# A change to a kernel

A Trainium2 kernel in Tile. Each change is traced through the code before it is run; then its result is given, and at the end why.

## The inputs

From the reference program:

~~~python
D_MODEL = 2048
BATCH = 1
SEQ = 256
DEPTH = 2
HEAD_DIM = 128
MIX_WIDTH = 2048
Q_BLOCK = 128
ROPE_THETA = 10000.0
EPS = 1e-6
MASKED = -1e30
FORCED = 1e9
NSA_HEADS = 8
NSA_KV_GROUPS = 2
NSA_CMP_LEN = 32
NSA_CMP_STRIDE = 16
NSA_CMP_HIDDEN = 256
NSA_SEL_LEN = 64
NSA_SEL_TOPN = 16
NSA_WINDOW = 512
DIFF_HEADS = 4
DIFF_QK_DIM = 64
DIFF_V_DIM = 128
DSA_HEADS = 12
DSA_KV_HEADS = 4
IDX_HEADS = 16
IDX_DIM = 64
DSA_TOPK_MAX = 256
MEM_HEADS = 4
MEM_LEN = 256
EVEN_SPLITS = (
    NSA_HEADS * HEAD_DIM,
    6 * NSA_KV_GROUPS * HEAD_DIM,
    NSA_HEADS * 3,
    NSA_HEADS * HEAD_DIM,
    DIFF_HEADS * 2 * DIFF_QK_DIM,
    DIFF_HEADS * 2 * DIFF_QK_DIM,
    DIFF_HEADS * DIFF_V_DIM,
    DIFF_HEADS * DIFF_V_DIM,
    MEM_HEADS * HEAD_DIM,
    MEM_HEADS * HEAD_DIM,
)
EVEN_IN = sum(EVEN_SPLITS)
ODD_IN = sum(ODD_SPLITS)
N_GROUPS = 4
GROUP_WIDTH = D_MODEL // N_GROUPS
HEAD_DIM_2 = 64
N_HEADS = GROUP_WIDTH // HEAD_DIM_2
RET_CHUNK = 128
HGRN_CHUNK = 32
def setup_inputs(seed=0):
    out = dict(first_inputs(seed))
    for name, value in second_inputs(seed + 1).items():
        if name != "x":
            out[name + "_2"] = value
    return out
def setup_inputs(seed=0):
    import zlib
    import numpy as np
    out = dict(_drawn_inputs(seed))
    spreads = {}
    factors = {'mem_norm_gain': 8.0,
     'mem_qk_gain': 6.76,
     'nsa_qk_gain': 4.892,
     'diff_qk_gain': 2.739,
     'diff_lambda': 3.585,
     'diff_subln_gain': 3.161,
     'dsa_qk_gain': 7.308,
     'mlstm_conv_b_2': 17.848,
     'mlstm_i_bias_2': 8.0,
     'rwkv_k_k_2': 64.0,
     'rwkv_ln_b_2': 13.369,
     'norm_post_mix_2': 2.727,
     'norm_post_ffn_2': 3.017,
     'hgrn_lb_logits_2': 4.503,
     'hgrn_norm_w_2': 4.988,
     'mlstm_norm_w_2': 7.411,
     'rwkv_w_up_2': 4.309,
     'rwkv_k_a_2': 4.41,
     'rwkv_ln_w_2': 5.288}
    for name, (base, spread) in spreads.items():
        noise = np.random.default_rng([zlib.crc32(name.encode()), seed]).standard_normal(out[name].shape)
        drawn = base * np.exp(spread * noise) if base else spread * noise
        out[name] = jnp.asarray(drawn.astype(out[name].dtype))
    for name, factor in factors.items():
        out[name] = (out[name] * factor).astype(out[name].dtype)
    return out
~~~

## The kernel

This version passes the check below. Parts that the changes do not touch are left out, as marked.

~~~python
import math
from contextlib import ExitStack, contextmanager
import numpy as np
import concourse.bacc as bacc
import concourse.bass as bass
import concourse.tile as tile
from concourse import bass_utils, mybir
FT = mybir.dt.float32
FR = mybir.dt.float32r
BF = mybir.dt.bfloat16
I32 = mybir.dt.int32
AF = mybir.ActivationFunctionType
OP = mybir.AluOpType
AX = mybir.AxisListType
PSUM = bass.MemoryType.PSUM
P = 128
T = 256
D = 2048
EPS = 1e-6
BIG = -1e30
def rope_tables(pos, half):
    inv = 10000.0 ** (-np.arange(half, dtype=np.float64) / half)
    ang = pos.astype(np.float64)[:, None] * inv[None, :]
    c, s = np.cos(ang).astype(np.float32), np.sin(ang).astype(np.float32)
    return np.concatenate([c, c], 1), np.concatenate([-s, s], 1)
def by_token(a):
    return np.ascontiguousarray(a.reshape(2, P, -1).transpose(1, 0, 2)).reshape(P, -1)
class Slab:
    def __init__(self):
        self.parts, self.at, self.n = [], {}, 0
    def add(self, name, a):
        a = np.asarray(a)
        if a.shape[0] < P:
            a = np.concatenate([a, np.zeros((P - a.shape[0], a.shape[1]), a.dtype)], 0)
        self.at[name] = (self.n, a.shape[1])
        self.parts.append(a.astype(np.float32, copy=False))
        self.n += a.shape[1]
    def array(self):
        return np.ascontiguousarray(np.concatenate(self.parts, 1))
def const0():
    s = Slab()
    i = np.arange(P)
    s.add("ones", np.ones((P, P)))
    s.add("pair", i[:, None] // 64 == i[None, :] // 64)
    c, sn = rope_tables(np.arange(T), 32)
    s.add("cos64", by_token(c))
    s.add("sin64", by_token(sn))
    for n, v in (("eps", EPS), ("one", 1.0), ("log1024", 10 * math.log(2.0))):
        s.add(n, np.full((P, 1), v))
    return s
# ... lines 51 to 80 left out
def decay_table():
    lg = np.log1p(-np.exp2(-5.0 - np.arange(8, dtype=np.float32))).astype(np.float32)
    rel = np.arange(T)[None, :] - np.arange(P)[:, None]
    d = np.exp(lg[:, None, None] * np.maximum(rel, 0).astype(np.float32)[None]) * (rel >= 0)
    return np.ascontiguousarray(d.transpose(1, 0, 2).astype(np.float32).reshape(P, -1))
SHARED = dict(X=4, xt=8, yt=4, wraw=3, whi=3, wlo=3, rows=3, ss=2, R=1, diag=1, tmp=2, etmp=1, tok=2, y=2, small=14, esmall=12, col=2)
FIRST = dict(g4=10, soft=3, softT=3, mk=2, mv=2, tq=1, k1=3, vc=1, w2=1, grow=1, kcT=1, hT=1, sc=2, gate=2, wi=2,
             pick=2, lam=1, lamv=1)
SECOND = dict(r2=16, g2=12, r1=4, a3=2, vf=2, mx=1, lora=1, nmu=1, mid=4, st=1, rtab=2, gate=3, den=2)
BANKS1 = dict(m=(0, 1, 2, 3), t=(5, 6), e=(4,), x=(5, 6), o=(7,))
BANKS_MIX = dict(m=(0, 1, 2), t=(3, 4), r=(3, 4), x=(5, 6), o=(7,))
BANKS_FFN = dict(m=(0, 1, 2, 3, 4, 5), t=(6, 7), x=(6, 7))
class Later:
    def __init__(self, make):
        self.make, self.made = make, {}
    def __getitem__(self, i):
        if i not in self.made:
            self.made[i] = self.make(i)
        return self.made[i]
def halves(x):
    return [x[:, m] for m in range(2)]
class Emitter:
    def __init__(self, tc, st, a, gains):
        self.tc, self.nc, self.a = tc, tc.nc, a
        self.sp = st.enter_context(tc.tile_pool(name="sp", bufs=1))
        self.ps = st.enter_context(tc.tile_pool(name="ps", bufs=1, space=PSUM))
        self.alias, self.banks = {}, {}
        self.dp = st.enter_context(tc.tile_pool(name="dp", bufs=2, space=bass.MemoryType.DRAM))
        self.at, self.tags = {}, {}
        self.side = iter(())
        self.load_slab(self.sp, "gains", gains)
        w = self.small(1)
        self.nc.vector.memset(w, 0.0)
        self.nc.scalar.activation(w, w, AF.Exp)
    def load_slab(self, pool, name, slab):
        tl = pool.tile([P, slab.n], FT, name=name)
        self.nc.sync.dma_start(tl, self.a[name])
        for k, (o, n) in slab.at.items():
            self.at[k] = tl[:, o : o + n]
    def scope(self, st, name, tags):
        self.lp, self.tags = st.enter_context(self.tc.tile_pool(name=name, bufs=1)), tags
    def c(self, name):
        return self.at[name]
    @contextmanager
    def using(self, **alias):
        old, self.alias = self.alias, {**self.alias, **alias}
        yield
        self.alias = old
    def on_the_way(self):
        return self.using(x="e", tmp="etmp", small="esmall")
    def t(self, shape, tag, dt=FT):
        tag = self.alias.get(tag, tag)
        pool, n = (self.lp, self.tags[tag]) if tag in self.tags else (self.sp, SHARED[tag])
        return pool.tile(shape, dt, tag=tag, bufs=n, name=tag)
    def phase(self, **banks):
        self.banks, self.turn = banks, {k: 0 for k in banks}
    def bank(self, use="x"):
        use = self.alias.get(use, use)
        use = use if use in self.banks else "x"
        b = self.banks[use][self.turn[use] % len(self.banks[use])]
        self.turn[use] += 1
        return self.ps.tile([P, 512], FT, tag=f"b{b}", name=f"b{b}")
    def small(self, n, tag="small"):
        return self.t([P, 16], tag)[:, :n]
    def weights(self, src, j, n):
        nc = self.nc
        raw = self.t([P, 1024], "wraw")[:, : j * n].rearrange("p (j c) -> p j c", j=j)
        hi = self.t([P, 1024], "whi", FR)[:, : j * n].rearrange("p (j c) -> p j c", j=j)
        lo = self.t([P, 1024], "wlo", FR)[:, : j * n].rearrange("p (j c) -> p j c", j=j)
        nc.sync.dma_start(raw, src.rearrange("(j p) c -> p j c", p=P))
        nc.scalar.copy(hi, raw)
        nc.vector.tensor_sub(lo, raw, hi.bitcast(FT))
        return hi, lo
    def mm3(self, out, l, r, start, stop, **kw):
        for i, (x, y) in enumerate(((0, 0), (0, 1), (1, 0))):
            self.nc.tensor.matmul(out, l[x], r[y], start=start and i == 0, stop=stop and i == 2, **kw)
    def by_tokens(self, xg, w, c0, n):
        out = [self.bank("m") for _ in range(2)]
        j = min(16, 1 << int(math.log2(1024 // n)))
        for k in range(0, 16, j):
            wt = self.weights(w[k * P : (k + j) * P, c0 : c0 + n], j, n)
            for i in range(j):
                kt = k + i
                for m in range(2):
                    x = self.x_part(xg, kt, slice(m * P, m * P + P))
                    self.mm3(out[m][:, :n], x, [q[:, i] for q in wt], kt == 0, kt == 15)
            next(self.side, None)
        return [o[:, :n] for o in out]
# ... lines 169 to 182 left out
    def by_channels1(self, xg, w, c0, n):
        out = self.bank("m")[:n, :T]
        wt = None
        j = 8
        for kt in range(16):
            if kt % j == 0:
                wt = self.weights(w[kt * P : (kt + j) * P, c0 : c0 + n], j, n)
            self.mm3(out, [q[:, kt % j] for q in wt], self.x_part(xg, kt), kt == 0, kt == 15)
        return out
    def turned_back(self, xg, w, c0, n):
        p = self.t([P, 512], "tok")[:n, :T]
        self.nc.scalar.copy(p, self.by_channels1(xg, w, c0, n))
        ps = self.bank()
        res = [ps[:, m * P : m * P + n] for m in range(2)]
        self.transposes(res, [p[:, m * P : m * P + P] for m in range(2)])
        return res
    def group_block(self, yg, w, k0, cb):
        ps = [self.bank("m") for _ in range(2)]
        for k in range(0, 4, 2):
            wt = self.weights(w[k0 + k * P : k0 + (k + 2) * P, cb * 512 : cb * 512 + 512], 2, 512)
            for i in range(2):
                for m in range(2):
                    self.mm3(ps[m], [q[:, k + i, m * P : m * P + P] for q in yg],
                             [q[:, i] for q in wt], k + i == 0, k + i == 3)
        return ps
    def out_group(self, yg, w, k0, dst, first):
        for cb in range(4):
            ps = self.group_block(yg, w, k0, cb)
            for m in range(2):
                if first:
                    self.nc.scalar.copy(dst[cb][m], ps[m])
                else:
                    self.nc.vector.tensor_add(dst[cb][m], ps[m], dst[cb][m])
    def pair(self, tag="xt"):
        return [self.t([P, 4, T], tag, FR) for _ in range(2)]
    def split(self, dst, src, scale=None):
        nc = self.nc
        hi, lo = dst
        if scale is None:
            nc.scalar.copy(hi, src)
            nc.vector.tensor_sub(lo, src, hi.bitcast(FT))
        else:
            nc.scalar.activation(hi, src, AF.Identity, scale=scale)
            nc.vector.scalar_tensor_tensor(lo, src, scale, hi.bitcast(FT), OP.mult, OP.subtract)
    def transposes(self, out, srcs):
        for o, s in zip(out, srcs):
            n = s.shape[0]
            self.nc.tensor.transpose(o, s, self.c("ident")[:n, :n])
    def x_pairs(self, X, gain, tag="xt", apart=0):
        pairs = Later(lambda g: self.pair(tag))
        def put(kt, rows, ps):
            self.split([q[:, kt % 4, rows] for q in pairs[kt // 4]], ps, gain[:, kt : kt + 1])
        def one(gm):
            g, m = gm
            ps = self.bank("t").rearrange("p (a b) -> p a b", a=4)
            for i in range(4):
                self.transposes([ps[:, i]], [X[g][m][:, i * P : i * P + P]])
            for i in range(4):
                put(4 * g + i, slice(m * P, m * P + P), ps[:, i])
# ... lines 242 to 258 left out
    def x_part(self, xg, kt, rows=slice(None)):
        g = kt // 4
        if isinstance(xg, Later) and kt % 4 == 0:
            xg[g], xg[min(g + 1, 3)]
        return [q[:, kt % 4, rows] for q in xg[g]]
    def row_scale_of(self, X):
        rows = Later(lambda i: self.row_scale(self.squares(X)))
        return Later(lambda n: rows[0][n])
    def squares(self, X, tag="ss"):
        ss = self.t([P, 2, 4], tag)
        for g in range(4):
            for m in range(2):
                junk = self.t([P, 512], "tmp")
                self.nc.scalar.activation(junk, X[g][m], AF.Square, accum_out=ss[:, m, g : g + 1])
        return ss
    def rsqrt(self, out, v, tmp, by=None):
        nc = self.nc
        y = out.bitcast(I32)
        nc.vector.tensor_scalar(y, v.bitcast(I32), 1, None, OP.logical_shift_right)
        nc.vector.tensor_scalar(y, y, -1, 0x5F3759DF, OP.mult, OP.add)
        nc.vector.tensor_scalar(v, v, -0.5, None, OP.mult)
        for _ in range(3):
            nc.vector.tensor_mul(tmp, out, out)
            nc.vector.tensor_mul(tmp, tmp, v)
            nc.vector.scalar_tensor_tensor(out, tmp, 1.5, out, OP.add, OP.mult)
        if by is not None:
            nc.vector.tensor_scalar(out, out, by, None, OP.mult)
    def row_scale(self, ss):
        nc = self.nc
        st = self.t([P, 7, 2], "rows")
        nc.vector.tensor_reduce(st[:, 5], ss, AX.X, OP.add)
        nc.vector.tensor_scalar(st[:, 5], st[:, 5], 1.0 / D, EPS, OP.mult, OP.add)
        self.rsqrt(st[:, 0], st[:, 5], st[:, 6])
        nc.vector.tensor_scalar(st[:, 1], st[:, 0], -1.0, None, OP.mult)
        nc.vector.tensor_mul(st[:, 2], st[:, 0], st[:, 0])
        nc.vector.tensor_scalar(st[:, 3], st[:, 2], 1.0 / 128, None, OP.mult)
        nc.vector.tensor_scalar(st[:, 4], st[:, 2], 1.0 / 64, None, OP.mult)
        return {n: st[:, i] for i, n in enumerate(("r", "-r", "rr", "rr128", "rr64"))}
    def spread_rows(self, r):
        nc = self.nc
        ps = self.bank()
        for m in range(2):
            d = self.t([P, P], "diag")
            nc.vector.tensor_scalar(d, self.c("ident"), r[:, m : m + 1], None, OP.mult)
            nc.tensor.matmul(ps[:, m * P : m * P + P], self.c("ones"), d, start=True, stop=True)
        R = self.t([P, T], "R")
        nc.scalar.copy(R, ps[:, :T])
        return R
    def head_scale(self, src, nh, dh, rows=None, m=0, n=P, eps=EPS):
        nc = self.nc
        sq = self.t([P, 512], "tmp")[:n, : nh * dh]
        nc.scalar.activation(sq, src, AF.Square)
        f, v, t = (self.small(nh)[:n] for _ in range(3))
        nc.vector.tensor_reduce(v, sq.rearrange("p (h d) -> p h d", h=nh), AX.X, OP.add)
        nc.vector.tensor_scalar(v, v, rows[f"rr{dh}"][:, m : m + 1] if rows else 1.0 / dh, eps, OP.mult, OP.add)
        self.rsqrt(f, v, t, rows["r"][:, m : m + 1] if rows else None)
        return f
    def gain_tables(self, tag, gain, cos, sin, dh, into=None):
        nc = self.nc
        n = cos.shape[1] // dh
        ab = self.t([P, 2, n, dh], tag) if into is None else into
        a, b = ab[:, 0], ab[:, 1]
        c3, s3 = (q.rearrange("p (m d) -> p m d", m=n) for q in (cos, sin))
        for m in range(n):
            nc.vector.tensor_mul(a[:, m], c3[:, m], gain)
            nc.vector.tensor_mul(
                b[:, m].rearrange("p (x y) -> p x y", x=2), s3[:, m].rearrange("p (x y) -> p x y", x=2),
                gain.rearrange("p (x y) -> p x y", x=2)[:, ::-1])
        return a, b
    def rope(self, dst, src, ct, st, nh, dh):
        nc = self.nc
        n = src.shape[0]
        tmp = self.t([P, 512], "tmp")[:n, : nh * dh]
        s3 = src.rearrange("p (h d) -> p h d", h=nh)
        half = dh // 2
        nc.vector.tensor_mul(dst.rearrange("p (h d) -> p h d", h=nh), s3, ct.unsqueeze(1).to_broadcast([n, nh, dh]))
        nc.vector.tensor_mul(
            tmp.rearrange("p (h x d) -> p h x d", h=nh, x=2),
            src.rearrange("p (h x d) -> p h x d", h=nh, x=2)[:, :, ::-1],
            st.rearrange("p (x d) -> p x d", x=2).unsqueeze(1).to_broadcast([n, nh, 2, half]))
        nc.vector.tensor_add(dst, dst, tmp)
    def soft(self, items, nk, fs):
        nc = self.nc
        n = len(items)
        ps = self.bank()[:, : n * nk]
        for i, (l, r, masks) in enumerate(items):
            o = i * nk
            for x, (ml, mr, mc) in enumerate(masks):
                w = mr.shape[1]
                nc.tensor.matmul(ps[:, o + mc : o + mc + w], ml, mr, start=x == 0, stop=False, skip_group_check=True)
            nc.tensor.matmul(ps[:, o : o + nk], l, r, start=not masks, stop=True, skip_group_check=True)
        ps3 = ps.rearrange("p (h k) -> p h k", h=n)
# ... lines 351 to 358 left out
    def turned(self, pt, nk):
        n = pt.shape[1]
        k = nk // P
        ps = self.bank()[:, : n * nk].rearrange("p (h k t) -> p h k t", h=n, k=k)
        for i in range(n):
            for j in range(k):
                self.transposes([ps[:, i, j]], [pt[:, i, j * P : j * P + P]])
        tt = self.t([P, 512], "softT")[:, : n * nk].rearrange("p (h k t) -> p h k t", h=n, k=k)
        self.nc.scalar.copy(tt, ps)
        return tt
    def values(self, out, tt, i, vs):
        k = tt.shape[2]
        for j in range(k):
            self.nc.tensor.matmul(out, tt[:, i, j], vs[j], start=j == 0, stop=j == k - 1)
    def y_turn(self, yg, m, y, scale=None):
        ps = self.bank().rearrange("p (a b) -> p a b", a=4)
        for j in range(4):
            self.transposes([ps[:, j]], [y[:, j * P : j * P + P]])
        if scale is None or scale.shape[1] == 1:
            self.split([q[:, :, m * P : m * P + P] for q in yg], ps, scale)
        else:
            for j in range(4):
                self.split([q[:, j, m * P : m * P + P] for q in yg], ps[:, j], scale[:, j : j + 1])
    def reci(self, src, n, by=None):
        nc = self.nc
        o = self.small(n)
        nc.vector.reciprocal(o, src)
        if by is not None:
            nc.vector.tensor_mul(o, o, by)
        return o
    def load_rows(self, src, tag):
        def make(g):
            x = self.t([P, 2, 512], tag)
            self.nc.sync.dma_start(x, src[:, g * 512 : g * 512 + 512].rearrange("(m p) c -> p m c", p=P))
            return halves(x)
        return Later(make)
    def mem_keys(self):
        nc = self.nc
        M = self.load_rows(self.a["mem"], "X")
        mg = self.x_pairs(M, self.c("gainm"), "g4")
        rows = self.row_scale_of(M)
        res = []
        for l in range(2):
# ... lines 402 to 404 left out
            if l == 0:
# ... lines 406 to 408 left out
                self.identb = self.lp.tile([P, P], BF, name="identb")
                nc.vector.tensor_copy(self.identb, self.c("ident"))
                self.futureb = self.lp.tile([P, P], BF, name="futureb")
# ... lines 412 to 425 left out
    def gate_rows(self, xg, w, c0, rows):
        ps = self.by_tokens(xg, w, c0, 512)
        z = self.t([P, 2, 512], "g4")
        for m in range(2):
            self.nc.scalar.activation(z[:, m], ps[m], AF.Silu, scale=rows["r"][:, m : m + 1])
        return [z[:, m] for m in range(2)]
# ... lines 432 to 435 left out
        ps = self.by_tokens(xg, w, cq, 512)
# ... lines 437 to 445 left out
    def mem_attention(self, proj, kv, yg):
# ... lines 447 to 449 left out
        for m in range(2):
# ... lines 451 to 465 left out
            self.y_turn(yg, m, y)
    def q_roped(self, ps, nh, dh, tabs, rows, m, qT):
        f = self.head_scale(ps, nh, dh, rows, m)
        q = self.t([P, 512], "tok")[:, : nh * dh]
        self.rope(q, ps, tabs[0][:, m], tabs[1][:, m], nh, dh)
        self.block_turn(qT, q, m)
        return f
    def block_turn(self, dst, src, m):
        n = src.shape[1] // P
        b = self.bank()[:, : n * P].rearrange("p (h t) -> p h t", h=n)
        self.transposes([b[:, h] for h in range(n)], [src[:, h * P : h * P + P] for h in range(n)])
        self.nc.scalar.copy(dst[:, :, m * P : m * P + P], b)
    def k_roped(self, ps, nh, dh, tabs, rows, m, kT):
        nc = self.nc
        n = nh * dh
        f = self.head_scale(ps, nh, dh, rows, m)
        kn = self.t([P, 512], "tok")[:, :n]
        nc.vector.tensor_mul(kn.rearrange("p (h d) -> p h d", h=nh), ps.rearrange("p (h d) -> p h d", h=nh),
                             f.unsqueeze(2).to_broadcast([P, nh, dh]))
        k = self.t([P, 512], "tok")[:, :n]
        self.rope(k, kn, tabs[0][:, m], tabs[1][:, m], nh, dh)
        self.block_turn(kT, k, m)
    def blocks(self, ps, j):
# ... lines 489 to 501 left out
    def hidden(self, bps, hp):
        for j, bp in enumerate(bps):
            w1 = self.a["nsa_cmp_w1"][0, j]
            for k in range(0, 32, 4):
                wt = self.weights(w1[k * P : k * P + 512], 4, 256)
                for i in range(4):
                    self.mm3(hp[:30, j], [q[:, k + i] for q in bp], [q[:, i] for q in wt], k + i == 0, k + i == 31,
                             skip_group_check=True)
                yield
# ... lines 511 to 526 left out
    def layer0(self, X, kv):
        nc = self.nc
        w = self.a["even_w_in"][0]
        xg = self.x_pairs(X, self.c("gain0"))
        rows = self.row_scale_of(X)
        self.R = Later(lambda i: self.spread_rows(rows["r"]))
        with self.on_the_way():
# ... lines 534 to 579 left out
            ps = self.turned_back(xg, w, 2560, 24)
            gates = []
            for m in range(2):
                e = self.t([P, 24], "gate")
                nc.scalar.activation(e, ps[m], AF.Exp, scale=rows["-r"][:, m : m + 1])
                nc.vector.tensor_scalar(e, e, 1.0, None, OP.add)
                nc.vector.reciprocal(e, e)
                gates.append(e.rearrange("p (h b) -> p h b", b=3))
            sz = [self.gate_rows(xg, w, 2584 + 512 * gi, rows) for gi in range(2)]
        wo = self.a["w_out"][0]
        yga = [self.pair("yt") for _ in range(2)]
        for gi in range(2):
            for m in range(2):
                self.nsa(gi, m, qT[gi], fs[gi][m], kcT, vc, kT, vs, gates[m][:, 4 * gi : 4 * gi + 4], sz[gi][m],
                         yga[gi])
        with self.on_the_way():
            proj = self.diff_in(xg, w, rows, tdq, tdk)
        for i in range(2):
            self.out_group(yga[i], wo, i * 512, X, False)
        ygd, ygm = self.pair("yt"), self.pair("yt")
        self.diff(proj, ygd)
        with self.on_the_way():
            proj = self.mem_in(0, xg, w, 5656, 6168, rows)
        self.mem_attention(proj, kv, ygm)
        for i, yg in enumerate((ygd, ygm)):
            self.out_group(yg, wo, 1024 + i * 512, X, False)
    def causal(self, m):
        return [(self.identb, self.futureb, m * P)]
# ... lines 608 to 612 left out
        ps = self.bank()[:, :64].rearrange("p (h c) -> p h c", h=4)
# ... lines 614 to 655 left out
        ps = self.by_tokens(xg, w, 3608, 512)
        qT = self.t([P, 4, T], "g4")
        fs = [self.q_roped(ps[m], 8, 64, tq, rows, m, qT) for m in range(2)]
        ps = self.by_tokens(xg, w, 4120, 512)
# ... lines 660 to 662 left out
        ps = self.by_tokens(xg, w, 4632, 512)
# ... lines 664 to 710 left out
    def layer1(self, X, xg, kv):
        nc = self.nc
        w = self.a["odd_w_in"][0]
        rows = self.row_scale_of(X)
# ... lines 715 to 753 left out
        yg = []
        wo = self.a["w_out"][1]
        for c in range(3):
            with self.on_the_way():
# ... lines 758 to 761 left out
            if c == 2:
                self.out_group(yg[0], wo, 0, X, False)
            yp = self.pair("yt")
            for m in range(2):
# ... lines 766 to 785 left out
        with self.on_the_way():
            proj = self.mem_in(1, xg, w, 5200, 5712, rows)
        self.out_group(yg[1], wo, 512, X, False)
        yg.append(self.pair("yt"))
        self.mem_attention(proj, kv, yg[3])
        for i in (2, 3):
            self.out_group(yg[i], wo, i * 512, X, False)
    def pick(self, m, qi, kiT, wi):
        nc = self.nc
        nk = P * (m + 1)
        step = 4 // (m + 1)
        acc = self.t([P, T], "k1")[:, :nk]
        for h0 in range(0, 16, 2 * step):
            for par in range(2):
# ... lines 800 to 807 left out
                for i in range(step):
                    h = h0 + par + 2 * i
                    s = rel[:, i * nk : i * nk + nk]
                    if h == 0:
                        nc.vector.tensor_scalar(acc, s, wi[:, h : h + 1], None, OP.mult)
                    else:
                        nc.vector.scalar_tensor_tensor(acc, s, wi[:, h : h + 1], acc, OP.mult, OP.add)
        last = acc[:, m * P : m * P + P]
        nc.vector.tensor_add(last, last, self.c("future"))
        for _ in range(8):
            mx = self.small(8)
            nc.vector.max(mx, acc)
            nc.vector.match_replace(acc, mx, acc, -3e38)
        nb = self.t([P, T], "pick", BF)[:, :nk]
        nc.vector.tensor_scalar(nb, acc, -2e38, BIG, OP.is_gt, OP.mult)
        last = nb[:, m * P : m * P + P]
        nc.vector.tensor_add(last, last, self.c("future"))
        return nb
    def rows_out(self, ps):
        p = self.t([P, 2, T], "tok")
        self.nc.vector.tensor_mul(p, ps, self.R[0].unsqueeze(1).to_broadcast([P, 2, T]))
        return p
    def pair_sums(self, src, n):
        res = []
        for b in range(0, n, 2):
            ps = self.bank().rearrange("p (a t) -> p a t", a=2)
            for i in range(min(2, n - b)):
                self.nc.tensor.matmul(ps[:, i], self.c("pair"), src[:, b + i], start=True, stop=True)
            res.append(ps)
        return res
    def by_tokens1(self, xg, w, c0, n):
        out = self.bank("m")[:, : 2 * n].rearrange("p (m c) -> p m c", m=2)
        j = min(16, 1 << int(math.log2(1024 // n)))
        for k in range(0, 16, j):
            wt = self.weights(w[k * P : (k + j) * P, c0 : c0 + n], j, n)
            for i in range(j):
                kt = k + i
                for m in range(2):
                    x = self.x_part(xg, kt, slice(m * P, m * P + P))
                    self.mm3(out[:, m], x, [q[:, i] for q in wt], kt == 0 and m == 0, kt == 15,
                             skip_group_check=True)
        return out
    def scaled_rows(self, ps, rows, func):
        v = self.t([P, 2, T], "g2")
        for m in range(2):
            self.nc.scalar.activation(v[:, m], ps[:, m], func, scale=rows["r"][:, m : m + 1])
        return v
    def turned_rows(self, dst, y):
        b = self.bank().rearrange("p (i t) -> p i t", i=2)
        for m in range(2):
            self.transposes([b[:, i, m * P : m * P + P] for i in range(2)],
                            [y[:, (2 * m + i) * P : (2 * m + i + 1) * P] for i in range(2)])
        dst(b)
    def retention(self, hf, xg, w, rows, tabs, yg):
        nc = self.nc
        qk = []
        for x in range(2):
            ps = self.by_tokens1(xg, w, 512 * x + 256 * hf, 256)
            q = self.t([P, 512], "tok")
            tt = self.t([P, 2, T], "g2")
            with self.using(x="m", tmp="etmp"):
                for m in range(2):
                    self.rope(q[:, m * T : m * T + T], ps[:, m], tabs[m][:, 2 * x], tabs[m][:, 2 * x + 1], 4, 64)
                self.turned_rows(lambda b: nc.scalar.copy(tt, b), q)
            qk.append(tt)
        qT, kT = qk
        v = self.scaled_rows(self.by_tokens1(xg, w, 1024 + 256 * hf, 256), rows, AF.Identity)
        sz = self.scaled_rows(self.by_tokens1(xg, w, 1536 + 256 * hf, 256), rows, AF.Silu)
        o = self.bank("o").rearrange("p (m c) -> p m c", m=2)
        for h in range(4):
            r = slice(64 * (h % 2), 64 * (h % 2) + 64)
            if h % 2 == 0:
                dec = self.t([P, 2, T], "g2")
                h0 = 4 * hf + h
                nc.sync.dma_start(dec, self.a["decay"][:, h0 * T : h0 * T + 2 * T].rearrange("p (h t) -> p h t", h=2))
            ps = self.bank()
            nc.tensor.matmul(ps[:, :T], kT[r, h // 2, :P], qT[r, h // 2], start=True, stop=True)
            nc.tensor.matmul(ps[:, T : T + P], kT[r, h // 2, P:], qT[r, h // 2, P:], start=True, stop=True)
            a = self.t([P, 384], "a3")
            nc.vector.tensor_mul(a[:, :T], ps[:, :T], dec[:, h % 2])
            nc.vector.tensor_mul(a[:, T:], ps[:, T : T + P], dec[:, h % 2, :P])
            self.head_out(o, a, h, v)
        of = o.rearrange("p m c -> p (m c)")
        f = self.head_scale(of, 8, 64)
        y = self.t([P, 512], "y")
        y3 = y.rearrange("p (h d) -> p h d", h=8)
        nc.vector.tensor_mul(y3, of.rearrange("p (h d) -> p h d", h=8), f.unsqueeze(2).to_broadcast([P, 8, 64]))
        nc.vector.tensor_mul(y, y, sz.rearrange("p m c -> p (m c)"))
        self.turned_rows(lambda b: self.split([q[:, 2 * hf : 2 * hf + 2] for q in yg], b), y)
    def head_out(self, o, a, h, v):
        c = slice(h * 64, h * 64 + 64)
        mm = self.nc.tensor.matmul
        mm(o[:, 0, c], a[:, :P], v[:, 0, c], start=True, stop=True)
        mm(o[:, 1, c], a[:, P:T], v[:, 0, c], start=True, stop=False)
        mm(o[:, 1, c], a[:, T : T + P], v[:, 1, c], start=False, stop=True)
    def hgrn(self, l, hf, xg, w, yg):
        nc = self.nc
        g2 = lambda: self.t([P, 2, T], "g2")
# ... lines 906 to 942 left out
        nc.tensor.matmul(o.rearrange("p a t -> p (a t)"), self.c("ident"), dg.rearrange("p a t -> p (a t)"),
                         start=True, stop=False, skip_group_check=True)
        for h in (128, 64, 32, 16, 8, 4, 2, 1):
            nb = T // (2 * h)
# ... lines 947 to 977 left out
            for par in range(2):
                r = slice(64 * par, 64 * par + 64)
                for i in range(2):
                    out = o[r, i].rearrange("p (b j k) -> p b j k", j=2, k=h)[:, :, 1]
                    nc.tensor.matmul(out, vc[:, i * P + 64 * par : i * P + 64 * par + 64], am[:, par, i],
                                     start=False, stop=h == 1, skip_group_check=True)
        sq = g2()
        nc.scalar.activation(sq, o, AF.Square)
# ... lines 986 to 994 left out
    def mlstm_gates(self, l, xg, w, rows):
        nc = self.nc
        g = self.t([P, T], "y")[:16]
        nc.vector.tensor_mul(g, self.by_channels1(xg, w, 6144, 16), self.R[0][:16])
        gt = self.bank()[:8]
        for i in range(2):
            nc.tensor.matmul(gt[:, i * T : i * T + T], self.c("ident")[:16, 8 * i : 8 * i + 8], g,
                             start=True, stop=True)
        G = [self.t([P, 512], "g2")[:8] for _ in range(2)]
        ai, F, x, M = (G[i // 2][:, i % 2 * T : i % 2 * T + T] for i in range(4))
        nc.vector.tensor_scalar(x, gt[:, T : 2 * T], self.c(f"fb{l}")[:8], None, OP.add)
        nc.scalar.activation(M, x, AF.Abs)
        nc.scalar.activation(M, M, AF.Exp, scale=-1.0)
        nc.scalar.activation(M, M, AF.Ln, bias=self.c("one")[:8])
        nc.vector.scalar_tensor_tensor(x, x, 0.0, M, OP.min, OP.subtract)
        for m in range(2):
            t = slice(m * P, m * P + P)
            nc.vector.tensor_tensor_scan(F[:, t], self.c("ones")[:8], x[:, t], F[:, P - 1 : P] if m else 0.0,
                                         OP.mult, OP.add)
        nc.vector.scalar_tensor_tensor(ai, gt[:, :T], self.c(f"ib{l}")[:8], F, OP.add, OP.subtract)
        MX = self.t([P, 384], "mx")[:8]
        nc.vector.tensor_tensor_scan(MX[:, :T], ai, ai, 0.0, OP.max, OP.max)
        nc.vector.tensor_copy(MX[:, T:], MX[:, P:T])
        nc.vector.tensor_add(x, F, MX[:, :T])
        nc.scalar.activation(x, x, AF.Exp, scale=-1.0)
        b = self.bank()[:, :64].rearrange("p (a m h) -> p a m h", a=2, m=2)[:, :, :, :8]
        for m in range(2):
            t = slice(m * P, m * P + P)
            self.transposes([b[:, 0, m], b[:, 1, m]], [ai[:, t], x[:, t]])
        at = self.t([P, 2, 2, 8], "gate")
        nc.vector.tensor_copy(at, b)
        return MX, at
    def mlstm(self, l, hf, xg, w, rows, gates, yg):
        nc = self.nc
        MX, at = gates
        cw, cb = self.c(f"convw{l}"), self.c(f"convb{l}")
        qk = []
# ... lines 1032 to 1049 left out
        for h in range(4):
# ... lines 1051 to 1054 left out
            for c0 in (0, T):
                nc.tensor.matmul(pd[:, c0 : c0 + P], self.identb, self.laterb, start=c0 == 0, stop=False,
                                 skip_group_check=True)
            nc.tensor.matmul(pd[:, :384], sel, MX, start=False, stop=True, skip_group_check=True)
            dm = self.t([P, 384], "a3")
            for m, cc in ((0, slice(0, T)), (1, slice(T, 384))):
# ... lines 1061 to 1068 left out
            nc.tensor.matmul(db[:, 0:1], dm[:, :P], one, start=True, stop=True)
            nc.tensor.matmul(db[:, 1:2], dm[:, P:T], one, start=True, stop=False)
            nc.tensor.matmul(db[:, 1:2], dm[:, T:], one, start=False, stop=True)
            nc.vector.tensor_copy(den[:, :, h], db)
        nc.scalar.activation(den, den, AF.Abs)
# ... lines 1074 to 1082 left out
        def out(b):
            for i in range(2):
                kt = 2 * hf + i
                self.split([q[:, kt] for q in yg], b[:, i], self.c(f"mlw{l}")[:, kt : kt + 1])
        self.turned_rows(out, y)
    def shifted(self, ps, dst, mu, one_mu):
        nc = self.nc
        p = self.rows_out(ps)
        for i in range(2):
            m, n = mu[:, i : i + 1], one_mu[:, i : i + 1]
            nc.vector.tensor_scalar(dst[:, i], p[:, i], n, None, OP.mult)
            nc.vector.scalar_tensor_tensor(dst[:, i, 1:], p[:, i, : T - 1], m, dst[:, i, 1:], OP.mult, OP.add)
# ... lines 1095 to 1139 left out
        for hf in range(2):
# ... lines 1141 to 1161 left out
    def rwkv_half(self, l, hf, r, k, v, sg, a, g, kk, t1, bv, nka, yg):
        nc = self.nc
        LAM = 0.6065306597126334
# ... lines 1165 to 1201 left out
        vt = g2()
        b = self.bank().rearrange("p (m a c) -> p m a c", m=2, a=2)
        for m in range(2):
            self.transposes([b[:, m, i] for i in range(2)], [v[:, i, m * P : m * P + P] for i in range(2)])
        nc.scalar.copy(vt, b.rearrange("p m a c -> p m (a c)"))
        kb = g2()
        b = self.bank().rearrange("p (x a c) -> p x a c", x=2, a=2)
        for x, src in enumerate((k, a)):
            self.transposes([b[:, x, i] for i in range(2)], [src[:, i, :P] for i in range(2)])
        nc.scalar.copy(kb, b.rearrange("p x a c -> p x (a c)"))
        heads = [(par, i, slice(64 * par, 64 * par + 64), i * P + 64 * par) for par in range(2) for i in range(2)]
        S = None
        for m in range(2):
            t = slice(m * P, m * P + P)
            grams = []
            for src in (a, k):
                gm = [self.t([P, 4, P], "r2") for _ in range(2)]
                for par in range(2):
                    ps = self.bank().rearrange("p (a x t) -> p a x t", a=2, x=2)
                    for i in range(2):
                        q = heads[2 * par + i][2]
                        mm(ps[:, i, 0], src[q, i, t], kk[q, i, t], start=True, stop=True)
                        mm(ps[:, i, 1], src[q, i, t], r[q, i, t], start=True, stop=True)
                    for x, n in enumerate(("past", "now")):
                        nc.vector.tensor_mul(gm[x][:, 2 * par : 2 * par + 2], ps[:, :, x],
                                             self.c(n).unsqueeze(1).to_broadcast([P, 2, P]))
                grams.append(gm)
            gb, gk = grams
            it, inv = (self.t([P, 4, P], "r2") for _ in range(2))
            nc.vector.tensor_mul(it, gb[0], self.c("nstep").unsqueeze(1).to_broadcast([P, 4, P]))
            nc.vector.tensor_add(it, it, self.c("ident").unsqueeze(1).to_broadcast([P, 4, P]))
            b = self.bank().rearrange("p (h t) -> p h t", h=4)
            self.transposes([b[:, h] for h in range(4)], [it[:, h] for h in range(4)])
            nc.scalar.copy(inv, b)
            for h in (2, 4, 8, 16, 32):
                left = lambda x: x.rearrange("p (b j k) -> p b j k", j=2, k=h)[:, :, 0]
                ps = self.bank()[:, :T].rearrange("p (h c) -> p h c", h=4)
                for i in range(4):
                    mm(ps[:, i].rearrange("p (b k) -> p b k", k=h), gb[0][:, i], left(inv[:, i]), start=True, stop=True)
                pl = self.t([P, T], "r1").rearrange("p (h c) -> p h c", h=4)
                nc.vector.tensor_mul(pl, ps, self.c(f"low{h}").unsqueeze(1).to_broadcast([P, 4, 64]))
                ps = self.bank()[:, :T].rearrange("p (h c) -> p h c", h=4)
                for i in range(4):
                    mm(ps[:, i], it[:, i], pl[:, i], start=True, stop=True)
                lv = inv.rearrange("p h (b j k) -> p (h b) j k", j=2, k=h)[:, :, 0]
                nc.vector.tensor_sub(lv, lv, ps.rearrange("p h (b k) -> p (h b) k", k=h))
                b = self.bank().rearrange("p (h t) -> p h t", h=4)
                self.transposes([b[:, i] for i in range(4)], [inv[:, i] for i in range(4)])
                nc.scalar.copy(it, b)
            u = self.t([P, T], "r1").rearrange("p (h c) -> p h c", h=4)
            for par in range(2):
                ps = self.bank()[:, :P].rearrange("p (i c) -> p i c", i=2)
                for i in range(2):
                    h = 2 * par + i
                    _, _, q, c = heads[h]
                    if S is not None:
                        mm(ps[:, i], kk[q, i, t], S[q, i], start=True, stop=False)
                    mm(ps[:, i], gk[0][:, h], vt[:, m, c : c + 64], start=S is None, stop=True)
                nc.scalar.copy(u[:, 2 * par : 2 * par + 2], ps)
            ps = self.bank()[:, :T].rearrange("p (h c) -> p h c", h=4)
            for h in range(4):
                mm(ps[:, h], it[:, h], u[:, h], start=True, stop=True)
            nu = self.t([P, T], "r1").rearrange("p (h c) -> p h c", h=4)
            nc.vector.tensor_scalar(nu, ps, -1.0, None, OP.mult)
            lu = self.t([P, T], "r1").rearrange("p (h c) -> p h c", h=4)
            for out, x, w in ((lu, nu[:64], lambda h: gb[0][:64, h, 64:]), (nu, lu[64:], lambda h: it[64:, h, 64:])):
                ps = self.bank()[:, :T].rearrange("p (h c) -> p h c", h=4)
                for h in range(4):
                    mm(ps[64:, h], w(h), x[:, h], start=True, stop=True)
                if out is lu:
                    nc.scalar.copy(lu[64:], ps[64:])
                else:
                    nc.vector.tensor_sub(nu[64:], nu[64:], ps[64:])
            y = self.t([P, T], "r1").rearrange("p (i j c) -> p i j c", i=2, j=2)
            for par in range(2):
                ps = self.bank()[:, :P].rearrange("p (i c) -> p i c", i=2)
                for i in range(2):
                    h = 2 * par + i
                    _, _, q, c = heads[h]
                    if S is not None:
                        mm(ps[:, i], r[q, i, t], S[q, i], start=True, stop=False)
                    mm(ps[:, i], gk[1][:, h], vt[:, m, c : c + 64], start=S is None, stop=False)
                    mm(ps[:, i], gb[1][:, h], nu[:, h], start=False, stop=True)
                nc.scalar.copy(y[:, :, par], ps)
            if m == 0:
                ps = self.bank()[:, :P].rearrange("p (i c) -> p i c", i=2)
                for h in range(4):
                    _, i, q, c = heads[h]
                    mm(ps[q, i], kb[:, 0, c : c + 64], vt[:, 0, c : c + 64], start=True, stop=False)
                    mm(ps[q, i], kb[:, 1, c : c + 64], nu[:, h], start=False, stop=True)
                S = self.t([P, 2, 64], "st")
                for i in range(2):
                    nc.vector.tensor_scalar(S[:, i], ps[:, i], dec[:, i : i + 1], None, OP.mult)
            y = y.rearrange("p i j c -> p (i j) c")
            mean, var, f, tmp = (self.small(4) for _ in range(4))
            bc = lambda x: x.unsqueeze(2).to_broadcast([P, 4, 64])
            nc.vector.tensor_reduce(mean, y, AX.X, OP.add)
            nc.vector.tensor_scalar(mean, mean, 1.0 / 64, None, OP.mult)
            nc.vector.tensor_sub(y, y, bc(mean))
            sq = self.t([P, T], "r1").rearrange("p (h c) -> p h c", h=4)
            nc.scalar.activation(sq, y, AF.Square)
            nc.vector.tensor_reduce(var, sq, AX.X, OP.add)
            nc.vector.tensor_scalar(var, var, 1.0 / 64, 64e-5, OP.mult, OP.add)
            self.rsqrt(f, var, tmp)
            nc.vector.tensor_mul(y, y, bc(f))
            b = self.bank()[:, :T].rearrange("p (i t) -> p i t", i=2)
            yf = y.rearrange("p h c -> p (h c)")
            self.transposes([b[:, i] for i in range(2)], [yf[:, i * P : i * P + P] for i in range(2)])
            z = self.t([P, T], "r1").rearrange("p (i t) -> p i t", i=2)
            for i in range(2):
                nc.scalar.activation(z[:, i], b[:, i], AF.Identity, scale=col("lnw", i), bias=col("lnb", i))
            nc.vector.tensor_add(z, z, bv[:, :, t])
            nc.vector.tensor_mul(z, z, g[:, :, t])
            self.split([q[:, 2 * hf : 2 * hf + 2, t] for q in yg], z)
    def last_group(self, yg, w, k0, acc, gain):
        nc = self.nc
        ss = [self.t([P, 4], "ss") for _ in range(2)]
        def take(cb, m, ps, pg):
            x = acc[cb][m]
            nc.vector.tensor_add(x, ps, x)
            junk = self.t([P, 512], "tmp")
            nc.scalar.activation(junk, x, AF.Square, accum_out=ss[m][:, cb : cb + 1])
            if cb < 3:
                nc.vector.tensor_mul(x, x, pg)
        def gains(cb):
            pg = self.t([P, 512], "y")
            nc.sync.dma_start(pg, gain[cb * 512 : cb * 512 + 512].partition_broadcast(P))
            return pg
        for cb in range(2):
            ps, pg = self.group_block(yg, w, k0, cb), gains(cb)
            for m in range(2):
                take(cb, m, ps[m], pg)
        with self.using(whi="xt", wlo="xt"):
            wts = [[self.weights(w[k0 + k * P : k0 + (k + 2) * P, cb * 512 : cb * 512 + 512], 2, 512)
                    for k in (0, 2)] for cb in (2, 3)]
        pgs = [gains(cb) for cb in (2, 3)]
        r = []
        for m in range(2):
            for cb in (2, 3):
                ps = self.bank("m")
                for k in range(4):
                    self.mm3(ps, [q[:, k, m * P : m * P + P] for q in yg],
                             [q[:, k % 2] for q in wts[cb - 2][k // 2]], k == 0, k == 3)
                take(cb, m, ps, pgs[cb - 2])
            v, t, f = (self.small(1) for _ in range(3))
            nc.vector.tensor_reduce(v, ss[m], AX.X, OP.add)
            nc.vector.tensor_scalar(v, v, 1.0 / D, EPS, OP.mult, OP.add)
            self.rsqrt(f, v, t)
            r.append(f)
        return pgs[1], r
    def add_scaled(self, dst, acc, pg, r, old):
        def make(g, m):
            if g == 3:
                self.nc.vector.tensor_mul(acc[g][m], acc[g][m], pg)
            self.nc.vector.scalar_tensor_tensor(dst[g][m], acc[g][m], r[m], old[g][m], OP.mult, OP.add)
            return dst[g][m]
        return [Later(lambda m, g=g: make(g, m)) for g in range(4)]
    def mixing(self, l, X):
        nc = self.nc
        w = self.a["w_in_2"][l]
        self.phase(**BANKS_MIX)
        keep = self.dp.tile([4, P, 2, 512], FT, name="keep")
        xg = self.x_pairs(X, self.c(f"premix{l}"))
        rows = self.row_scale_of(X)
        self.R = Later(lambda i: self.spread_rows(rows["r"]))
        def table(m):
            tb = self.t([P, 4, 64], "rtab")
            for i, (n, f) in enumerate((("cos64", 1.0), ("sin64", 1.0), ("cos64", 0.125), ("sin64", 0.125))):
                nc.vector.tensor_scalar(tb[:, i], self.c(n)[:, m * 64 : m * 64 + 64], rows["r"][:, m : m + 1], f,
                                        OP.mult, OP.mult)
            return tb
        tabs = Later(table)
        ys = [self.pair("yt") for _ in range(4)]
        with self.using(x="r", small="esmall"):
            self.rwkv(l, X, keep, xg, w, ys[3])
        gates = self.mlstm_gates(l, xg, w, rows)
        for hf in range(2):
            self.mlstm(l, hf, xg, w, rows, gates, ys[2])
        for hf in range(2):
            self.hgrn(l, hf, xg, w, ys[1])
        for hf in range(2):
            self.retention(hf, xg, w, rows, tabs, ys[0])
        acc = [halves(self.t([P, 2, 512], "X")) for _ in range(4)]
        wo = self.a["w_out_2"][l]
        for i, g in enumerate((3, 2, 1)):
            self.out_group(ys[g], wo, g * 512, acc, i == 0)
        def old(g, m):
            x = self.t([P, 512], "g2")
            nc.vector.tensor_copy(x[:, :1], acc[3][1][:, :1])
            nc.sync.dma_start(x, keep[g, :, m])
            return x
        olds = [[old(g, m) for m in range(2)] for g in range(4)]
        pg, r = self.last_group(ys[0], wo, 0, acc, self.a["norm_post_mix_2"][l])
        return self.add_scaled(acc, acc, pg, r, olds)
    def ffn(self, l, X):
        nc = self.nc
        self.phase(**BANKS_FFN)
        wg, wu, wd = (self.a[f"w_ffn_{n}_2"][l] for n in ("gate", "up", "down"))
        xg = self.x_pairs(X, self.c(f"preffn{l}"), apart=2)
        rows = self.row_scale_of(X)
        acc = [[self.t([P, 512], "r2") for _ in range(2)] for _ in range(4)]
        last = None
        for g in range(11):
            ps = self.by_tokens(xg, wg, g * 512, 512)
            s = [self.t([P, 512], "g2") for _ in range(2)]
            for m in range(2):
                nc.scalar.activation(s[m], ps[m], AF.Silu, scale=rows["r"][:, m : m + 1])
            ps = self.by_tokens(xg, wu, g * 512, 512)
            for m in range(2):
                nc.vector.scalar_tensor_tensor(s[m], ps[m], rows["r"][:, m : m + 1], s[m], OP.mult, OP.mult)
            if last is not None:
                self.out_group(last, wd, (g - 1) * 512, acc, g == 1)
            last = self.pair("yt")
            for m in range(2):
                self.y_turn(last, m, s[m])
        pg, r = self.last_group(last, wd, 10 * 512, acc, self.a["norm_post_ffn_2"][l])
        return self.add_scaled(X, acc, pg, r, X)
def cols(v):
    return np.ascontiguousarray(np.asarray(v).reshape(-1, P).T)
def rep(v):
    return np.broadcast_to(np.asarray(v).reshape(1, -1), (P, np.asarray(v).size))
def gain_slab(a):
    s = Slab()
    s.add("ident", np.eye(P))
    s.add("gainm", cols(a["mem_norm_gain"]))
    for l in range(2):
        s.add(f"gain{l}", cols(a["norm_gain"][l]))
        s.add(f"premix{l}", cols(a["norm_pre_mix_2"][l]))
        s.add(f"preffn{l}", cols(a["norm_pre_ffn_2"][l]))
    return s
def param_slab(a):
    s = Slab()
    for l in range(2):
        s.add(f"memq{l}", cols(a["mem_qk_gain"][l, 0]))
        s.add(f"memk{l}", cols(a["mem_qk_gain"][l, 1]))
        s.add(f"dsaq{l}", rep(a["dsa_qk_gain"][0, l]))
        s.add(f"diffq{l}", rep(a["diff_qk_gain"][0, l]))
        s.add(f"cpos{l}", np.asarray(a["nsa_cmp_pos"])[0, l].T)
    for l in range(4):
        s.add(f"nsaq{l}", rep(a["nsa_qk_gain"][0, l]))
    s.add("lam", rep(a["diff_lambda"][0]))
    s.add("subln", cols(a["diff_subln_gain"][0]))
    return s
def param2(a):
    s = Slab()
    f = lambda n, l: np.asarray(a[n + "_2"])[l]
    for l in range(2):
        for n, k in (("hgrnw", "hgrn_norm_w"),
                     ("mlw", "mlstm_norm_w"), ("mu", "rwkv_mu"), ("w0", "rwkv_w0"), ("a0", "rwkv_a0"),
                     ("kk", "rwkv_k_k"), ("ka", "rwkv_k_a"), ("rk", "rwkv_r_k"), ("lnw", "rwkv_ln_w"),
                     ("lnb", "rwkv_ln_b"), ("convb", "mlstm_conv_b"), ("hlog", "hgrn_lb_logits")):
            s.add(n + str(l), cols(f(k, l)))
        s.add(f"convw{l}", f("mlstm_conv_w", l).reshape(4, 8, P).transpose(2, 1, 0).reshape(P, 32))
        s.add(f"ib{l}", f("mlstm_i_bias", l)[:, None])
        s.add(f"fb{l}", f("mlstm_f_bias", l)[:, None])
    s.add("v01", cols(f("rwkv_v0", 0)))
    return s
def lora_arrays(a):
    res = []
    for l in range(2):
        f = lambda n: np.asarray(a[n + "_2"])
        wa = np.concatenate([f("rwkv_w_up")[l], f("rwkv_a_up")[l]], 0)
        vd = f("rwkv_v_down")[0].reshape(4, P, 32).transpose(1, 0, 2).reshape(P, P)
        res.append(np.concatenate([wa, f("rwkv_g_up")[l], vd], 1))
    return np.ascontiguousarray(np.stack(res))
def block1(e):
    with ExitStack() as st:
        e.phase(**BANKS1)
        e.scope(st, "first", FIRST)
        kv = e.mem_keys()
        X = e.load_rows(e.a["x"], "X")
        e.layer0(X, kv[0])
        e.layer1(X, e.x_pairs(X, e.c("gain1")), kv[1])
    return X
def block2(e, X):
    nc = e.nc
    with ExitStack() as st:
        e.scope(st, "second", SECOND)
        e.load_slab(e.lp, "consts2", const2())
        e.load_slab(e.lp, "params2", e.params[1])
        e.identb = e.lp.tile([P, P], BF, name="identb2")
        nc.vector.tensor_copy(e.identb, e.c("ident"))
        e.laterb = e.lp.tile([P, P], BF, name="laterb")
        nc.vector.tensor_copy(e.laterb, e.c("later"))
        lb = e.lp.tile([P, 12], FT, name="lb")
        l0, l1, mx = e.c("hlog0"), e.c("hlog1"), lb[:, 8:]
        nc.vector.tensor_max(mx, l0, l1)
        nc.vector.tensor_sub(lb[:, :4], l1, mx)
        nc.vector.tensor_sub(lb[:, 4:8], l0, mx)
        nc.scalar.activation(lb[:, :8], lb[:, :8], AF.Exp)
        nc.vector.tensor_add(mx, lb[:, :4], lb[:, 4:8])
        nc.vector.reciprocal(mx, mx)
        nc.vector.tensor_mul(lb[:, :4], lb[:, :4], mx)
        nc.vector.tensor_mul(lb[:, 4:8], lb[:, 4:8], mx)
        e.at["lb"] = lb
        for l in range(2):
            X = e.mixing(l, X)
            X = e.ffn(l, X)
    return X
WEIGHTS = ("mem_w_kv", "w_out", "even_w_in", "nsa_cmp_w1", "nsa_cmp_w2", "odd_w_in", "w_in_2", "w_out_2",
           "w_ffn_gate_2", "w_ffn_up_2", "w_ffn_down_2", "norm_post_mix_2", "norm_post_ffn_2")
def kernel(**inputs):
    a = {k: np.asarray(v) for k, v in inputs.items()}
    params, gains = [param_slab(a), param2(a)], gain_slab(a)
    arrays = {k: a[k] for k in WEIGHTS}
    arrays.update(x=a["x"][0], mem=a["mem"][0], lora=lora_arrays(a), v_up=a["rwkv_v_up_2"][0], decay=decay_table(),
                  gains=gains.array(), consts0=const0().array(), consts1=const1().array(), consts2=const2().array(),
                  params1=params[0].array(), params2=params[1].array())
    nc = bacc.Bacc("TRN2", target_bir_lowering=False, num_devices=1)
    aps = {k: nc.dram_tensor(f"in_{k}_dram", v.shape, mybir.dt.from_np(v.dtype), kind="ExternalInput").ap()
           for k, v in arrays.items()}
    out = nc.dram_tensor("out_0_dram", (T, D), FT, kind="ExternalOutput").ap()
    with tile.TileContext(nc) as tc, ExitStack() as st:
        e = Emitter(tc, st, aps, gains)
        e.params = params
        X = block1(e)
        X = block2(e, X)
        for g in range(4):
            for m in range(2):
                nc.sync.dma_start(out[m * P : m * P + P, g * 512 : g * 512 + 512], X[g][m])
    res = bass_utils.run_bass_kernel_spmd(
        nc, [{f"in_{k}_dram": np.ascontiguousarray(v) for k, v in arrays.items()}], core_ids=[0])
    return res.results[0]["out_0_dram"].reshape(1, T, D)
~~~

## The check

Each version is built for the chip and then run in the instruction-level simulator with its race detector on. The run must end, and the outputs must be finite and agree with the reference within bounds. A version can fail by a data race, a semaphore race, a deadlock, NaN or inf, wrong values, a read of memory that it has not written, or a refusal by the build. The simulator fills memory that was never written with NaN and refuses most reads of bytes that still belong to an earlier tile. Tile gives a tile its slot at its first write; tiles of one tag take their slots in the order in which the code first writes them, while other ready work may be reordered; a deadlock over slots is found when the kernel is built.

## Change 1, to the kernel above

~~~diff
--- before.py
+++ after.py
@@ -1374,16 +1374,16 @@
         ys = [self.pair("yt") for _ in range(4)]
         with self.using(x="r", small="esmall"):
             self.rwkv(l, X, keep, xg, w, ys[3])
+        for hf in range(2):
+            self.retention(hf, xg, w, rows, tabs, ys[0])
         gates = self.mlstm_gates(l, xg, w, rows)
         for hf in range(2):
             self.mlstm(l, hf, xg, w, rows, gates, ys[2])
         for hf in range(2):
             self.hgrn(l, hf, xg, w, ys[1])
-        for hf in range(2):
-            self.retention(hf, xg, w, rows, tabs, ys[0])
         acc = [halves(self.t([P, 2, 512], "X")) for _ in range(4)]
         wo = self.a["w_out_2"][l]
-        for i, g in enumerate((3, 2, 1)):
+        for i, g in enumerate((3, 0, 2)):
             self.out_group(ys[g], wo, g * 512, acc, i == 0)
         def old(g, m):
             x = self.t([P, 512], "g2")
@@ -1391,7 +1391,7 @@
             nc.sync.dma_start(x, keep[g, :, m])
             return x
         olds = [[old(g, m) for m in range(2)] for g in range(4)]
-        pg, r = self.last_group(ys[0], wo, 0, acc, self.a["norm_post_mix_2"][l])
+        pg, r = self.last_group(ys[1], wo, 512, acc, self.a["norm_post_mix_2"][l])
         return self.add_scaled(acc, acc, pg, r, olds)
     def ffn(self, l, X):
         nc = self.nc
~~~

### Trace

1. The diff, in order.
 - Hunk 1a: in `mixing`, both `retention` halves move from after `hgrn` to directly after `rwkv`.
 - Hunk 1b: `out_group` order changes from groups (3, 2, 1) to (3, 0, 2). This touches `acc` (tag `X`) and rows `g * 512` of `wo`.
 - Hunk 2: `last_group` takes `ys[1]` with k0 = 512 in place of `ys[0]` with k0 = 0.

2. Does the arithmetic survive? `ys[g]` is multiplied by `wo` rows from g*512. Groups 3, 0, 2 use rows 1536, 0 and 1024, and the last uses 512. Each group appears once, and `i == 0` still makes group 3 the one that initialises `acc`. The square sums in `last_group` follow the fourth addition, as before. Values agree apart from summation order.

3. Are the moved reads written in time? `rows`, `tabs`, `xg` and `ys` all exist before `rwkv`. `tabs` is a `Later`, filled on first use from `cos64`, `sin64` and `rows["r"]`. `retention` calls `self.bank` outside the `using(x="r", ...)` block, so it still gets banks 5 and 6. The names close cleanly.

4. Now `yt`. `pair` makes two tiles, so `ys` makes eight, while `SHARED` gives `yt=4`. Only two pairs fit at once. Slots follow first writes.
 - Before: ys[3], ys[2], then ys[1] (needs ys[3] released), then ys[0] (needs ys[2] released).
 - After: ys[3], ys[0], then ys[2] (needs ys[3] released), then ys[1] (needs ys[0] released).
 The last reader of ys[3] is `out_group(ys[3], ...)`, coded after `hgrn`. It must therefore run while the third writer is held.

5. What must `out_group(ys[3])` get first? `group_block` takes `self.bank("m")` (tags b0, b1, b2) and `weights` (`wraw`, `whi`, `wlo`, three slots each). Tiles of one tag are first written in code order. So every weight tile and m bank of the `mlstm` and `hgrn` halves must precede it. The question is whether those can finish with ys[2] unwritten.

6. First trip, `mlstm` hf = 0. It ends with `self.turned_rows(out, y)`. `b = self.bank()` takes 5 or 6, the transposes fill it, and `out(b)` calls `split` into `ys[2]`. That split is the first write of ys[2] and has no slot. The bank stays occupied, because its reader cannot run.

7. `mlstm` hf = 1. Its loop `for h in range(4)` writes `pd` and `db`; the lines that allocate them are left out. The printed end again calls `turned_rows`, which needs a default x bank. Only two x banks exist, one pinned. If any default bank in this half, or in the `hgrn` work after it, lands on the pinned tag, it waits for the split. Alternation makes that the second such request.

8. `hgrn` next. Its g2 tiles come after those of `mlstm`, twelve slots in all. In hf = 0, `sq = g2()` is written only from the finished `o`, which accumulates products of `am`. The lines that produce `am` (947 to 977) are left out, as are its banks. If they pass through x banks they stand behind step 7, so `sq` is not written. The g2 tiles of hf = 1 come after `sq`, so not all of its projections can be evacuated from the three m banks. The m banks still held then stall `out_group`.

9. Could the old order have hit the same knot? There `mlstm` owned a free pair. The held writers were `hgrn`, then `retention`. `retention` hf = 0 does pin an x bank at its end, but `retention` hf = 1 takes its four projections through m banks into `tok` and `g2` first, including the turns under `using(x="m", tmp="etmp")`. Only its head loop needs x banks, and no later m bank or weight tile is queued behind that loop except `out_group` itself. So `out_group(ys[3])` could run, and the chain opened. In the new order a whole `hgrn` is queued between the pinned bank and the release.

10. Remaining places. `acc` takes `X` slots as before. The `old` tiles still wait through `acc[3][1]`. `last_group` borrows `xt` after the projections. No new unordered access appears, since slot reuse is tracked.

11. Weighing: the circle is ys[2] slot → `out_group(ys[3])` → m banks of `hgrn` → g2 and x banks → the bank held by the split into ys[2]. It would be found when slots are assigned at build. Its only unseen links are the bank choices in the omitted lines of `mlstm` and `hgrn`. The forecast is a deadlock over slots.

Verdict before the run: it deadlocks (chance of passing: 10 in 100).

### Result

The version deadlocked.

~~~text
DeadlockException: Deadlock detected!
Tile yt_9155 (needed by I-13130, InstActivation from kernel.py::225) is waiting for a slot of tag 'yt' (without tag= or offset=, a tile's tag is its name) of pool 'sp' (bufs=4); all of that tag's slots are held by yt_9151, yt_9152, yt_9157, yt_9158.
Tile b5_13657 (needed by I-13658, InstMatmult from kernel.py::1063) is waiting for a slot of tag 'b5' (without tag= or offset=, a tile's tag is its name) of pool 'ps' (bufs=1); all of that tag's slots are held by b5_13125.
Tile b6_13668 (needed by I-13669, InstMatmult from kernel.py::1056) is waiting for a slot of tag 'b6' (without tag= or offset=, a tile's tag is its name) of pool 'ps' (bufs=1); all of that tag's slots are held by b6_13650.
Tile tok_14996 (needed by I-14997, InstTensorTensor from kernel.py::828) is waiting for a slot of tag 'tok' (without tag= or offset=, a tile's tag is its name) of pool 'sp' (bufs=2); all of that tag's slots are held by tok_14618, tok_14748.
Tile b1_15242 (needed by I-15252, InstMatmult from kernel.py::156) is waiting for a slot of tag 'b1' (without tag= or offset=, a tile's tag is its name) of pool 'ps' (bufs=1); all of that tag's slots are held by b1_14752.
Tile whi_15302 (needed by I-15305, InstTensorCopy from kernel.py::151) is waiting for a slot of tag 'whi' (without tag= or offset=, a tile's tag is its name) of pool 'sp' (bufs=3); all of that tag's slots are held by whi_15244, whi_15262, whi_15284.
Tile b2_15281 (needed by I-15289, InstMatmult from kernel.py::156) is waiting for a slot of tag 'b2' (without tag= or offset=, a tile's tag is its name) of pool 'ps' (bufs=1); all of that tag's slots are held by b2_14875.
Tile wraw_15363 (needed by I-15366, InstDMACopy from kernel.py::150) is waiting for a slot of tag 'wraw' (without tag= or offset=, a tile's tag is its name) of pool 'sp' (bufs=3); all of that tag's slots are held by wraw_15301, wraw_15323, wraw_15341.
[cut]
~~~

## Trying a fix

Steps 4 to 8 found this fault: yt_9155, the pair of `mlstm`, waits behind the four held `yt` slots, and b5_13125 stays held. The repair drains `ys[3]` and `ys[0]` before `mlstm`, so neither later pair waits; early `out_group` calls need no extra space.

~~~diff
--- before.py
+++ after.py
@@ -1377,4 +1377,8 @@
         for hf in range(2):
             self.retention(hf, xg, w, rows, tabs, ys[0])
+        acc = [halves(self.t([P, 2, 512], "X")) for _ in range(4)]
+        wo = self.a["w_out_2"][l]
+        for i, g in enumerate((3, 0)):
+            self.out_group(ys[g], wo, g * 512, acc, i == 0)
         gates = self.mlstm_gates(l, xg, w, rows)
         for hf in range(2):
@@ -1382,8 +1386,5 @@
         for hf in range(2):
             self.hgrn(l, hf, xg, w, ys[1])
-        acc = [halves(self.t([P, 2, 512], "X")) for _ in range(4)]
-        wo = self.a["w_out_2"][l]
-        for i, g in enumerate((3, 0, 2)):
-            self.out_group(ys[g], wo, g * 512, acc, i == 0)
+        self.out_group(ys[2], wo, 2 * 512, acc, False)
         def old(g, m):
             x = self.t([P, 512], "g2")
~~~

Both finished pairs are read by products whose m banks and weight tiles now precede those of `mlstm`, so all four `yt` slots come free without waiting for later work. The summation order stays 3, 0, 2, 1. The new risk is tag `X`: `acc` holds its four slots through `mlstm` and `hgrn`, and a left-out line there that takes an `X` tile would deadlock. No printed line there does, so a pass is likelier. Chance of passing: 82 in 100.

The patched version passed the check.

The pass confirms that draining both pairs before `mlstm` opens the circle and that holding `acc` in `X` fits; not run on a chip, the patch cures the fault for the check. "the pair of `mlstm`" is one tile of that pair, and "neither later pair waits" is false: each still waits for a release, now coded earlier. The projections of `mlstm` now queue behind two `out_group` calls. Draining only `ys[3]` early was not tried.

## Why change 1 failed

The rule, given under "The check", is that tiles of one tag are first written in code order. The m banks and weight tiles of an `out_group` coded last therefore come behind those of every stage before it, and a writer that needs its release must not hold up the m banks and weight tiles of those stages.

The original kernel was protected because `mlstm` wrote `ys[2]` while a pair was free. There `hgrn` did wait for the release of `ys[3]`. That its wait held up no bank or weight tile needed before `out_group` rests on left-out lines and on the pass of that version.

On a chip. The build stops while the instructions are being ordered, so no program exists and nothing reaches a chip.

The trace in hindsight. The forecast was right. Steps 4 to 8 decided it, and the message confirms the holders of `yt`. The number of b5_13125, just before I-13130, marks b5 as the pinned bank, which settles step 6's "5 or 6".

Step 3's "it still gets banks 5 and 6" is false for the turns of the `rope` output, which run under `using(x="m", tmp="etmp")`; step 9 has this right. Step 9's "Only its head loop needs x banks" is false: the last `turned_rows` of `retention`, after the loop, takes one too. Its conclusion stands, since no m bank or weight tile of `retention` comes after that turn.

Steps 7, 8 and the `hgrn` part of 9 rested on left-out lines. The message bears out step 7's second request on the pinned bank. Step 8's `g2` link is not shown: the printed part names `tok` at that place, and the rest is cut. Step 11's "only unseen links are the bank choices" is false, since the SBUF tiles that `hgrn` takes in those lines are not printed either. The patched version passed, so the check finds no second fault in it.

To carry over. When stages that write tiles of one scarce tag are reordered, list the first writers in the new order and find the first without a slot. Then check whether the reader that frees a slot takes banks or weight tiles coded behind work that needs what that writer pins.
